# A change to a kernel

A Trainium2 kernel in raw Bass. Each change is traced through the code before it is run; then its result is given, and at the end why.

## The inputs

From the reference program:

~~~python
D_MODEL = 1024
BATCH = 1
SEQ = 512
DEPTH = 1
D_FF = 2816
D_PLE = 256
D_GMLP = D_MODEL
N_SGU_GROUPS = 4
CHUNK = 128
D_POOL = D_MODEL
POOL_WINDOWS = (2, 4, 8, 16)
N_POOL_GROUPS = len(POOL_WINDOWS)
D_IN = 2 * D_GMLP + D_POOL + 2 * D_MODEL
EPS = 1e-6
PLE_DIM = 256
D_MIX = D_MODEL
HEAD_DIM = 64
RMS_EPS = 1e-6
CONV_W = D_MIX // 4
CONV_K = 3
NSA_HEADS = 6
NSA_KV_HEADS = 2
NSA_GROUP = NSA_HEADS // NSA_KV_HEADS
NSA_W = NSA_HEADS * HEAD_DIM
NSA_KV_W = NSA_KV_HEADS * HEAD_DIM
CMP_BLOCK = 32
CMP_STRIDE = 16
SLC_BLOCK = 64
SLC_TOPK = 16
WIN = 512
Q_BLOCK = 128
FORCE_SCORE = 1e4
DIL_PAIRS = ((128, 1), (512, 4), (2048, 16))
DIL_HEADS_PER_PAIR = 2
DIL_HEADS = DIL_HEADS_PER_PAIR * len(DIL_PAIRS)
DIL_W = DIL_HEADS * HEAD_DIM
DIL_BLOCK = 128
IN_SIZES = ((CONV_W,) * 4
            + (NSA_W,) + (NSA_KV_W,) * 6
            + (NSA_HEADS * 3, NSA_W)
            + (DIL_W,) * 4)
D_IN_2 = sum(IN_SIZES)
_drawn_inputs = setup_inputs
def setup_inputs(seed=0):
    out = dict(first_inputs(seed))
    for name, value in second_inputs(seed + 1).items():
        if name != "x":
            out[name + "_2"] = value
    return out
def setup_inputs(seed=0):
    import zlib
    import numpy as np
    out = dict(_drawn_inputs(seed))
    spreads = {}
    factors = {'ffn1_pre_g': 4.346,
     'ffn1_post_g': 6.114,
     'mix_pre_g': 3.965,
     'sgu_norm_g': 23.774,
     'sgu_b': 8.0,
     'pool_scale': 6.094,
     'mix_post_g': 4.649,
     'ffn2_pre_g': 7.28,
     'ffn2_post_g': 8.0,
     'ple_pre_g': 8.0,
     'ple_post_g': 5.193,
     'norm_mix_2': 3.697,
     'conv_b_2': 34.098,
     'cmp_pe_2': 3.257,
     'p_2': 4.297,
     'w_ple_gate_2': 6.116,
     'w_ple_proj_2': 4.275}
    for name, (base, spread) in spreads.items():
        noise = np.random.default_rng([zlib.crc32(name.encode()), seed]).standard_normal(out[name].shape)
        drawn = base * np.exp(spread * noise) if base else spread * noise
        out[name] = __import__('jax').numpy.asarray(drawn.astype(out[name].dtype))
    for name, factor in factors.items():
        out[name] = (out[name] * factor).astype(out[name].dtype)
    return out
~~~

## The kernel

This version passes the check below. Parts that the changes do not touch are left out, as marked.

~~~python
from contextlib import ExitStack
import concourse.bass as bass
from concourse import mybir
F32 = mybir.dt.float32
F32R = mybir.dt.float32r
BF16 = mybir.dt.bfloat16
ALU = mybir.AluOpType
ACT = mybir.ActivationFunctionType
AX = mybir.AxisListType.X
T = 512
D = 1024
KD = D // 128
# ... lines 13 to 15 left out
SLOTS = 4
# ... lines 17 to 22 left out
        self.sem, self.at, self.n = sem, {}, 0
    def event(self, key, by=1):
        self.n += by
        self.at[key] = self.n
        return self.sem, by
class Idle:
    def then_inc(self, sem, by):
        return self
class Engine:
    def __init__(self, e):
        self.e, self.met = e, {}
    def wait_ge(self, signal, key):
# ... lines 35 to 42 stand in the diff
        return self.e.activation(*a, **kw) if self.e else Idle()
    def tensor_copy(self, *a):
        return self.e.tensor_copy(*a) if self.e else Idle()
    def tensor_tensor(self, *a):
        return self.e.tensor_tensor(*a) if self.e else Idle()
# ... lines 48 to 65 left out
    def dma_start(self, *a):
        return self.e.dma_start(*a) if self.e else Idle()
# ... lines 68 to 77 left out
def two_blocks(nc, A, out):
    ctx = ExitStack()
    with ctx:
        base, top = 16512, 229344
        place = {"at": base}
        def at(name, shape, dt, offset):
            return nc.alloc_sbuf_tensor_at(name, shape, dt, offset=offset)
# ... lines 85 to 93 left out
        h, _ = sb("h", [128, KD, T], F32)
        xh, _ = sb("xh", [128, KD, T], F32R)
        xl, _ = sb("xl", [128, KD, T], F32R)
        ah, ah_o = sb("ah", [128, KD, T], F32R)
        al, al_o = sb("al", [128, KD, T], F32R)
        bh, bh_o = sb("bh", [128, KD, T], F32R)
        bl, bl_o = sb("bl", [128, KD, T], F32R)
        f, f_o = sb("f", [128, KD, T], F32)
        raw, raw_o = sb("raw", [128, SLOTS, 1024], F32)
        wlo = at("wlo", [128, SLOTS, 1024], F32R, raw_o)
        whi, _ = sb("whi", [128, SLOTS, 1024], F32R)
        act_t, _ = sb("act_t", [128, 4, T], F32)
        tmp_t, _ = sb("tmp_t", [128, 4, T], F32)
        sq_t, sq_o = sb("sq_t", [128, 2, T], F32)
        rpre, _ = sb("rpre", [128, T], F32)
        rtok, _ = sb("rtok", [128, 4], F32)
        m_o = place["at"]
        place["at"] += 12 * 1024
        vnt, vnt_o = sb("vnt", [128, 4, 256], F32)
        ident, _ = sb("ident", [128, 128], F32)
        ones, _ = sb("ones", [128, 128], F32)
        cols, _ = sb("cols", [128, 96], F32)
        half, _ = sb("half", [128, 16], F32)
        mcaus, _ = sb("mcaus", [128, 4, 128], BF16)
        mband, _ = sb("mband", [128, 2, 128], BF16)
        md4, _ = sb("md4", [128, 4, 128], BF16)
        md16, _ = sb("md16", [128, 4, 128], BF16)
        mcmp, _ = sb("mcmp", [128, 4, 31], F32)
        eps, _ = sb("eps", [128, 1], F32)
        inv, _ = sb("inv", [128, 16], F32)
        gates, _ = sb("gates", [128, 4, 18], F32)
        mv, _ = sb("mv", [128, 4, 2], F32)
        bnst, _ = sb("bnst", [128, 4, 2, 6], F32)
        lnr, _ = sb("lnr", [128, 4], F32)
        rows, _ = sb("rows", [96, 128], F32)
        post, _ = sb("post", [128, 16], F32)
        poolw = at("poolw", [128, 4, 2, 256], F32, m_o)
        poolw_lo = at("poolw_lo", [128, 4, 512], F32R, m_o)
# ... lines 132 to 142 stand in the diff
        csum = at("csum", [128, 2, 528], F32, f_o + 8448)
        diff = at("diff", [128, KD, T], F32, bl_o)
        prow = at("prow", [128, 4, 256], F32, bh_o + 6 * 2048)
        qn = at("qn", [128, 3, T], F32, bh_o)
# ... lines 147 to 173 left out
        G = [ctx.enter_context(nc.psum_tensor(f"G{i}", [128, T], F32)) for i in range(4)]
        X = [ctx.enter_context(nc.psum_tensor(f"X{i}", [128, T], F32)) for i in range(4)]
# ... lines 176 to 179 left out
        tmps = [tmp_t[:, i, :] for i in range(4)]
        sqs = [sq_t[:, i, :] for i in range(2)]
        every = []
        def signal(name):
            every.append(Signal(ctx.enter_context(nc.semaphore(name))))
            return every[-1]
# ... lines 186 to 188 left out
        ws_in, sgub_in, poolw_in, p_in = signal("ws_in"), signal("sgub_in"), signal("poolw_in"), signal("p_in")
        w1_in, w2_in, pe_in, out_done = signal("w1_in"), signal("w2_in"), signal("pe_in"), signal("out_done")
        unit_read, acc_done, turned = signal("unit_read"), signal("acc_done"), signal("turned")
        sum_done, spread_done, prep_mm = signal("sum_done"), signal("spread_done"), signal("prep_mm")
        f_turned = signal("f_turned")
# ... lines 194 to 199 stand in the diff
        w_lo, x_lo, h_done, f_scaled = signal("w_lo"), signal("x_lo"), signal("h_done"), signal("f_scaled")
        r_done, diag_dve, rpre_done, mixed = signal("r_done"), signal("diag_dve"), signal("rpre_done"), signal("mixed")
        pt_dve, normed_dve = signal("pt_dve"), signal("normed_dve")
        scaled, h_summed = signal("scaled"), signal("h_summed")
        stored, nm_done, p_scaled = signal("stored"), signal("nm_done"), signal("p_scaled")
        const, gated_done, summed, pool_done = signal("const"), signal("gated_done"), signal("summed"), signal("pool_done")
        units = []
        plan = {}
        end_of = {}
        def add_units(group, pieces_of, nk, wid, ends):
            first = len(units)
            for k0 in range(0, nk, 2):
                units.append((pieces_of(k0, min(2, nk - k0)), min(2, nk - k0), wid))
            plan[group] = (first, nk, wid)
            end_of[len(units) - 1] = (group, ends)
        def plain(w, parts, row0=0):
            def pieces(k0, n):
                o, got = 0, []
                for c0, c1 in parts:
                    src = w[row0 + k0 * 128:row0 + (k0 + n) * 128, c0:c1].rearrange("(k p) c -> p k c", p=128)
                    got.append((0, 128, 0, n, o, c1 - c0, src))
# ... lines 221 to 235 stand in the diff
        ffn_units("ffn1", A["ffn1_w_gate"][0], A["ffn1_w_up"][0], A["ffn1_w_down"][0])
        win = A["w_in"][0]
        halves("v", win, KD, D)
# ... lines 239 to 283 left out
        def wout_pieces(c0):
            def part(p0, p1, k, r0):
                return (p0, p1, k, 1, 0, 512, wout2[r0:r0 + p1 - p0, c0:c0 + 512].rearrange("p (k c) -> p k c", k=1))
            def pieces(k0, n):
                got = []
                for i, k in enumerate(out2_k[k0:k0 + n]):
                    if 2 <= k < 5:
                        got += [part(64 * g, 64 * g + 64, i, 256 + 192 * g + 64 * (k - 2)) for g in range(2)]
                    else:
                        got.append(part(0, 128, i, k * 128))
                return got
# ... lines 295 to 297 left out
        for c in range(2):
            halves("pg2", A["w_ple_gate_2"][0], KD, 0, (c,))
            if c == 0:
                halves("pp2", A["w_ple_proj_2"][0], 2)
# ... lines 302 to 307 stand in the diff
            return whi[:, n % SLOTS, :], wlo[:, n % SLOTS, :]
        colat, r = {}, 0
        for name, n in COLS:
# ... lines 311 to 313 left out
            return cols[:, colat[name] + m:colat[name] + m + 1]
        def tiles_of(hi, lo, key, n=KD, first=0):
            return [(hi[:, first + k, :], lo[:, first + k, :], (key, k)) for k in range(n)]
# ... lines 317 to 326 stand in the diff
                ahead(first + u // 2)
                for ti in range(tiles):
                    if ti in pumps:
                        pump(background)
                    if hooks and (u, ti) in hooks:
                        hooks[u, ti]()
# ... lines 333 to 335 left out
        TURNS = [[DIL + 8 * r_ + p for p in turn] for r_ in range(3) for turn in ((0, 1), (2, 3), (4,), (5,), (6,), (7,))]
# ... lines 337 to 372 left out
        def ft(i, c):
            return ftok[:, i, c * 512:(c + 1) * 512]
        def part(k, half):
# ... lines 376 to 381 stand in the diff
        def tensor(pe):
            background = []
            g_free = [[] for _ in range(4)]
            def ready(signal, key, half):
                pe.wait_ge(signal, (*key, half) if key[0] in HALVED else key)
            def gemm(group, x, tiles, by_token=False, order=None, pumps=(), hooks=None, ks=None, head=False, tail=False, banks=G, by_k=False):
                first, nk, wid = plan[group]
                order = order or list(range(tiles))
# ... lines 390 to 455 left out
            def tail_hooks(st, u):
                return {(u, 3, "mid"): lambda: turn_f(st, 0)}
# ... lines 458 to 467 left out
            def total(st, j, sq, first=False, end=False):
                if first and st in x0_after:
                    pe.wait_ge(rooted, x0_after[st])
                for i in range(4):
                    t = pe.matmul(X[0][:, i:i + 1], sq(i), ones[:, 0:1], first and i == 0, end and i == 3)
                t.then_inc(*sum_done.event((st, j)))
# ... lines 474 to 495 left out
            def prepare():
# ... lines 497 to 511 left out
                for n, d in enumerate((4, 16)):
                    oh = scr[0:d, 1, n * 128:n * 128 + 128]
                    pe.wait_ge(const, ("onehot", n))
                    if n:
                        pe.wait_ge(scaled, "ws")
# ... lines 517 to 532 stand in the diff
            pe.wait_ge(const, "ident")
            fill(2)
            pe.wait_ge(g_in, "g")
            pe.transpose(X[2][:, 0:8], rows[0:8, :], ident[0:8, 0:8]).then_inc(*prep_mm.event("g"))
# ... lines 537 to 540 left out
            hooks = pre_hooks("s0")
# ... lines 542 to 546 left out
            for c in range(2):
                gemm(("v", c), XT["x1"], 4, by_token=True, head=c == 0,
                     hooks=head_hooks("p1", True, pre_hooks("s1")) if c == 0 else None)
# ... lines 550 to 611 left out
            def embed(p, load):
                for k in range(2):
                    pe.wait_ge(p_in, p)
# ... lines 615 to 621 stand in the diff
            ffn("ffn2", XT["x2"], "p3", head_hooks("p2", False, pre_hooks("s2")), (3,), head=True)
            drain(background)
            gemm(("pg", 0), XT["x3"], 4, by_token=True, head=True, hooks=head_hooks("p3", True, pre_hooks("s3")))
            g_free[:] = [[(activated, ("pg", 0, i))] for i in range(4)]
            gemm(("pg", 1), XT["x3"], 4, by_token=True)
            for i in range(4):
                for c in range(2):
                    n = plan["pp", c][0]
                    bank = G[(2 * i + c) % 4]
# ... lines 631 to 635 left out
                    for k in range(2):
                        hi, lo, key = PT["p"][k]
# ... lines 638 to 937 left out
        def scalar(act):
            background = []
            split = {"n": 0, "reach": 0}
            def split_hi():
# ... lines 942 to 947 stand in the diff
                if n == LAST[0]:
                    act.wait_ge(acc_done, (("out2", 1), OUT2_ORDER[1][-1]))
                act.activation(parts_of(n)[0][:, 0:size], raw[:, n % SLOTS, 0:size], ACT.Copy).then_inc(*w_hi.event(n))
            def ahead(n):
                while split["n"] <= min(n + split["reach"], len(units) - 1):
                    split_hi()
            def operand(x, k, src):
                hi, _, key = x[k]
                act.activation(hi, src, ACT.Copy).then_inc(*x_hi.event(key))
            def root_f(st, i, bias=None):
# ... lines 958 to 960 left out
                act.activation(rpost[:, i:i + 1], ss1[:, i:i + 1], ACT.Sqrt, bias=bias0[:, i:i + 1] if bias is None else bias,
                               scale=1.0 / D).then_inc(*rooted.event((st, i)))
            def square_f(st, c, i):
                n = 4 * c + i
                if n > 1:
                    act.wait_ge(squared, (st, (n - 2) // 4, (n - 2) % 4))
                act.activation(sqs[n % 2], ft(i, c), ACT.Square,
                               accum_out=(ss1 if c else ss0)[:, i:i + 1]).then_inc(*squared.event((st, c, i)))
# ... lines 969 to 1023 left out
            def start_hi(k):
                act.wait_ge(h_done, ("x0", k))
                act.wait_ge(scaled, "g")
                act.activation(xh[:, k, :], hs[k], ACT.Copy, scale=col("ffn1_pre_g", k)).then_inc(*x_hi.event(("x0", k)))
            def root(st, key):
                act.wait_ge(sum_done, (st, key))
                act.activation(rtok[:, :], X[0][:, 0:4], ACT.Sqrt, bias=eps[:, 0:1], scale=1.0 / D).then_inc(*rooted.event(st))
            def sqrt_soon():
# ... lines 1032 to 1060 stand in the diff
                    root_f(post, i)
                cross(post, pre, gain, head, factor)
            def split_half(n, kk):
                act.wait_ge(raw_in[n], n)
                act.activation(whi[:, n, kk * 512:(kk + 1) * 512], raw[:, n, kk * 512:(kk + 1) * 512],
                               ACT.Copy).then_inc(*w_hi.event(n if kk else (n, "half")))
# ... lines 1067 to 1440 left out
        def vector(dve):
            background = []
            split = {"n": 0, "reach": 0}
            def split_lo():
                n = split["n"]
# ... lines 1446 to 1451 stand in the diff
            def ahead(n):
                while split["n"] <= min(n + split["reach"], len(units) - 1):
                    split_lo()
            def operand(x, k, src):
                hi, lo, key = x[k]
                dve.wait_ge(x_hi, key)
                dve.tensor_tensor(lo, src, hi.bitcast(F32), ALU.subtract).then_inc(*x_lo.event(key))
            def operand_scaled(x, k, gain):
                hi, lo, key = x[k]
# ... lines 1461 to 1598 left out
            def prepare():
# ... lines 1600 to 1610 left out
                dve.tensor_copy(wst[:, :, :].rearrange("p g s -> p (g s)"), X[2][:, :]).then_inc(*scaled.event("ws"))
# ... lines 1612 to 1614 left out
                for n in range(2):
                    dve.wait_ge(prep_mm, ("onehot", n))
                    dve.tensor_scalar(scr[:, 0, 128 + n * 128:256 + n * 128], X[3 - n][:, n * 128:n * 128 + 128], -1.0, -NEG,
                                      ALU.add, ALU.mult).then_inc(*scaled.event(("md", n)))
# ... lines 1619 to 1632 stand in the diff
                            if g >= 2:
                                dve.wait_ge(gated_done, (name, g - 2, p))
                            elif name == "ffn2" and g == 1:
                                dve.wait_ge(x_lo, ("p", p))
                            dve.wait_ge(rpre_done, st)
                            dve.tensor_tensor(acts[slot], G[p][:, :], rpre[:, :], ALU.mult).then_inc(*scaled.event((name, g, p)))
# ... lines 1639 to 1649 stand in the diff
            def start_lo(k):
                operand_scaled(XT["x0"], k, "ffn1_pre_g")
            dve.wait_ge(prep_mm, "g")
            dve.tensor_copy(cols[:, 0:8], X[2][:, 0:8]).then_inc(*scaled.event("g"))
            dve.wait_ge(scaled, "g")
            def split_half(n, kk):
                dve.wait_ge(w_hi, n if kk else (n, "half"))
# ... lines 1657 to 1802 left out
                dve.tensor_copy(ft(i, c), G[i][:, :]).then_inc(*f_scaled.event(("wo", c, i)))
# ... lines 1804 to 1827 left out
                dve.tensor_copy(rpre[:, :], X[0][:, :]).then_inc(*rpre_done.event("s4"))
# ... lines 1829 to 2164 left out
        def gpsimd(pool):
            background = []
            def ahead(n):
                pass
# ... lines 2169 to 2178 left out
            def pieces(dst, src, sig, key):
                pool.dma_start(dst, src).then_inc(*sig.event(key, 16))
            def prepare():
# ... lines 2182 to 2188 stand in the diff
                                           compare_op=ALU.is_ge, fill=0.0, base=0)
                t.then_inc(*const.event("ws"))
                for t in range(15):
                    k = pool.memset(inv[:, t:t + 1], 1.0 / (t + 1))
                k.then_inc(*const.event("inv"))
# ... lines 2194 to 2211 left out
                for n, d in enumerate((4, 16)):
# ... lines 2213 to 2215 left out
                    pool.affine_select(out=oh, in_=oh, compare_op=ALU.not_equal, fill=1.0, base=0,
                                       pattern=[[0, 128 // d], [1, d]], channel_multiplier=-1).then_inc(*const.event(("onehot", n)))
                yield
                yield
                for n, md in enumerate((md4, md16)):
                    mt = scr[:, 0, 128 + n * 128:256 + n * 128]
                    pool.wait_ge(scaled, ("md", n))
                    for b in range(3):
# ... lines 2224 to 2239 stand in the diff
                               pattern=[[-1, 128]], channel_multiplier=1).then_inc(*const.event("ident"))
            pool.memset(ones[:, :], 1.0).then_inc(*const.event("ones"))
            pool.memset(eps[:, :], EPS).then_inc(*const.event("eps"))
# ... lines 2243 to 2253 left out
            for c in range(2):
                for m in range(4):
                    j = 4 * c + m
                    gi = j // 2
                    lo, src = 0, cpad[:, m, :]
# ... lines 2259 to 2261 left out
                    for n in range(gi + 1):
# ... lines 2263 to 2269 left out
                        src = dst
            for j in range(KD):
                pool.wait_ge(mixed, ("yb", j))
# ... lines 2273 to 2279 stand in the diff
            pool.wait_ge(h_done, ("x4", 7, 1))
            pool.wait_ge(sum_done, ("s4", "acc"))
            pool.memset(stat[:, :], 0.0).then_inc(*const.event("stat"))
            pool.memset(sq_t[:, :, :], 0.0)
            pool.memset(vcs[:, :], 0.0).then_inc(*const.event("zeros"))
# ... lines 2285 to 2298 left out
            for j in range(3):
# ... lines 2300 to 2302 left out
                pool.tensor_tensor(tmps[(0, 1, 3)[j]], acts[j], odil[:, j, :], ALU.mult).then_inc(*gated_done.event(("dz", j)))
            for k in (0, 1, 2, 3, 4, 5, 6, 7):
                pool.wait_ge(x_lo, ("o", k))
            pieces(prow[:, :, :], A["p_2"][0, 0].rearrange("(i p) c -> p i c", p=128), p_in, "p2")
            pieces(grow[:, :], A["norm_final_2"].rearrange("(a c) -> a c", a=1).partition_broadcast(128), gain_in, "gain")
        def sync(sp):
# ... lines 2309 to 2316 stand in the diff
            sp.dma_start(rows[0:8, :], A["ffn1_pre_g"][0].rearrange("(a c) -> a c", c=128)).then_inc(*g_in.event("g", 16))
            for n in range(4):
                sp.dma_start(xrow[:, :, n * 256:(n + 1) * 256],
                             A["x"][0].rearrange("(i p) c -> p i c", p=128)[:, :, n * 256:(n + 1) * 256]).then_inc(*x_in[n].event("x", 16))
                if n < 3:
# ... lines 2322 to 2330 stand in the diff
                            A[name][0].rearrange("(a c) -> a c", c=128)
                        sp.dma_start(rows[colat[name]:colat[name] + n, :], src).then_inc(*row_in.event("rows", 16))
            orow = out[0].rearrange("(i p) c -> p i c", p=128)
            for i in range(4):
                for c in ((1, 0) if i == 3 else (0, 1)):
                    sp.wait_ge(mixed if c else activated, ("out", i))
# ... lines 2337 to 2345 left out
        def _(e):
# ... lines 2347 to 2365 left out
def kernel(**inputs):
# ... lines 2367 to 2377 left out
    for i, (shape, dtype) in enumerate(_OUTS):
        dt = _mybir.dt.from_np(_np.dtype(dtype))
        outs.append(nc.dram_tensor(f"out_{i}_dram", shape, dt, kind="ExternalOutput").ap())
# ... lines 2381 to 2383 left out
~~~

## The check

Each version is built for the chip and then run in the instruction-level simulator with its race detector on. The run must end, and the outputs must be finite and agree with the reference within bounds. A version can fail by a data race, a semaphore race, a deadlock, NaN or inf, wrong values, a read of memory that it has not written, or a refusal by the build. The simulator fills memory that was never written with NaN and refuses most reads of bytes that still belong to an earlier tile.

## Change 1, to the kernel above

~~~diff
--- before.py
+++ after.py
@@ -35,8 +35,8 @@
         if self.e and self.met.get(signal, 0) < signal.at[key]:
             self.met[signal] = signal.at[key]
             self.e.wait_ge(signal.sem, signal.at[key])
-    def matmul(self, out, lhs, rhs, start, stop):
-        return self.e.matmul(out, lhs, rhs, start=start, stop=stop) if self.e else Idle()
+    def matmul(self, out, lhs, rhs, start, stop, onto=False):
+        return self.e.matmul(out, lhs, rhs, start=start, stop=stop, skip_group_check=onto) if self.e else Idle()
     def transpose(self, *a):
         return self.e.transpose(*a) if self.e else Idle()
     def activation(self, *a, **kw):
@@ -132,11 +132,21 @@
         poolw_hi = [at(f"poolw_hi{i}", [128, 2, 512], F32R, o) for i, o in enumerate((sq_o, vnt_o))]
         wst = at("wst", [128, 4, 128], F32, m_o + 8192)
         sgub = at("sgub", [128, 4, 128], F32, m_o + 10240)
-        scr = at("scr", [128, 2, T], F32, bl_o)
+        scr = at("scr", [128, 2, T], F32, m_o)
         gate1 = at("gate1", [128, 4, T], F32, ah_o)
         sqf = at("sqf", [128, 2, 4, 2, 256], F32, f_o)
         acc = sqf[:, :, :, :, :].rearrange("p h b a c -> p h b (a c)")
-        wsr = at("wsr", [128, 4, 128], F32, bh_o)
+        wsr = at("wsr", [128, 4, 128], F32, m_o + 4096)
+        mixh = at("mixh", [128, 3, 7, 256], F32R, ah_o)
+        mixl = at("mixl", [128, 3, 7, 256], F32R, ah_o + 21504)
+        mixr = at("mixr", [128, 4, 256], F32, ah_o + 43008)
+        near = at("near", [128, 2, 2, 1024], F32, ah_o + 47104)
+        near_lo = at("near_lo", [128, 2, 2, 1024], F32R, ah_o + 47104)
+        far = [at(f"far{i}", [128, 1024], F32, o) for i, o in enumerate((sq_o, vnt_o))]
+        far_lo = [at(f"far_lo{i}", [128, 1024], F32R, o) for i, o in enumerate((sq_o, vnt_o))]
+        pemb_hi = at("pemb_hi", [128, 2, T], F32R, m_o)
+        pemb_lo = at("pemb_lo", [128, 2, T], F32R, m_o + 4096)
+        prow1 = at("prow1", [128, 4, 256], F32, m_o + 8192)
         xrow = f[:, :, :].rearrange("p k t -> p (k t)").rearrange("p (i c) -> p i c", i=4)
         vtok = ftok = xrow
         cpad = at("cpad", [128, 4, 528], F32, f_o)
@@ -194,6 +204,7 @@
         sgu_done, pooled_done = signal("sgu_done"), signal("pooled_done")
         score_done, p_turned, o_done = signal("score_done"), signal("p_turned"), signal("o_done")
         cmp_done = signal("cmp_done")
+        down_in, w_summed = [signal(f"down_in{p}") for p in range(3)], signal("w_summed")
         w_hi, x_hi, squared, rooted = signal("w_hi"), signal("x_hi"), signal("squared"), signal("rooted")
         diag_act, activated, taken, exp_done = signal("diag_act"), signal("activated"), signal("taken"), signal("exp_done")
         pt_act, od_done, normed_act = signal("pt_act"), signal("od_done"), signal("normed_act")
@@ -221,15 +232,35 @@
                     o += c1 - c0
                 return got
             return pieces
+        PARTS = ((0, 3), (3, 6), (6, 9), (9, 11))
+        STEPS = (("P1", (0, 1)), ("P2", (0, 1)), ("P5", (0, 1)), ("P1", (2,)), ("P2", (2,)), ("P5", (2,)),
+                 ("P6", (0, 1)), ("P6", (2,)), ("P3", (0, 1)), ("P7", (0, 1)), ("P7", (2,)), ("P3", (2,)),
+                 ("P4", (0, 1)), ("P4", (2,)))
+        LEFT = {"P1": 0, "P2": 1, "P4": 2, "P5": 3, "P6": 4, "P7": 5, "P3": 6}
+        LEFT_OF = {"P1": "a", "P2": "b", "P4": "b", "P5": "s", "P6": "s", "P7": "s", "P3": "s"}
+        RIGHT = {"P1": (0, 0), "P5": (0, 0), "P6": (0, 0), "P4": (0, 0), "P7": (0, 512), "P2": (1, 0), "P3": (1, 512)}
+        SUM_OF = {"P5": "T1", "P6": "T2", "P7": "T3", "P4": "T4"}
+        ADDS_TO = {"P1": (0, 0, 1), "P2": (0, 0, 1), "P6": (0, 1, -1), "P3": (0, 1, 1), "P5": (1, 1, 1), "P7": (1, 1, -1),
+                   "P4": (1, 0, 1)}
+        IN_RING = ("P1", "P2", "P5", "P6")
+        made = {}
         def ffn_units(name, wg, wu, wd):
-            for hf, (g0, g1) in enumerate(((0, 6), (6, 11))):
+            for q, (g0, g1) in enumerate(PARTS):
                 for g in range(g0, g1):
                     c = g * 256
                     add_units((name, "gu", g), lambda k0, n, c=c: plain(wg, [(c, c + 256)])(k0, n) + [
                         (p0, p1, k, m, 256, w, src) for p0, p1, k, m, o, w, src in plain(wu, [(c, c + 256)])(k0, n)],
-                        KD, 512, 3)
+                        KD, 512, 1 if q and g == g0 else 3)
+                if q < 3:
+                    plan[name, "fast", q] = (len(units), None, 512)
+                    for product, pairs in STEPS:
+                        made[len(units)] = (name, q, product, pairs)
+                        if pairs == (2,):
+                            end_of[len(units)] = ((name, "fast", q, product), 1)
+                        units.append((None, len(pairs), 512))
+                    continue
                 for c in range(2):
-                    add_units((name, "dn", hf, c), plain(wd, [(c * 512, c * 512 + 512)], g0 * 256), 2 * (g1 - g0), 512, 3)
+                    add_units((name, "dn", c), plain(wd, [(c * 512, c * 512 + 512)], g0 * 256), 2 * (g1 - g0), 512, 3)
         def halves(name, w, nk, c0=0, cs=(0, 1)):
             for c in cs:
                 add_units((name, c), plain(w, [(c0 + c * 512, c0 + c * 512 + 512)]), nk, 512, 3)
@@ -302,6 +333,35 @@
         LAST = [plan["pp2", c][0] for c in range(2)]
         def read_of(n):
             return (w_lo, n) if n in LAST else (acc_done, end_of[n]) if n in end_of else (unit_read, n)
+        def in_raw(n):
+            return n not in made or made[n][2] in IN_RING
+        def down_block(p, product):
+            row, c = RIGHT[product]
+            return near[:, p, row, c:c + 512] if p < 2 else far[row][:, c:c + 512]
+        def down_source(n):
+            _, _, product, pairs = made[n]
+            row, c = RIGHT[product]
+            return near[:, 0:2, row, c:c + 512] if len(pairs) == 2 else far[row][:, c:c + 512]
+        def ring(tile, n):
+            two = len(made[n][3]) == 2
+            return tile[:, n % SLOTS, :].rearrange("p (a c) -> p a c", a=2) if two else tile[:, n % SLOTS, 0:512]
+        def down_lo(n):
+            _, _, product, pairs = made[n]
+            if product in IN_RING:
+                return ring(wlo, n)
+            row, c = RIGHT[product]
+            return near_lo[:, 0:2, row, c:c + 512] if len(pairs) == 2 else far_lo[row][:, c:c + 512]
+        def down_parts(n, j):
+            _, _, product, pairs = made[n]
+            row, c = RIGHT[product]
+            c0 = slice(j * 512, j * 512 + 512)
+            if product in IN_RING:
+                lo = wlo[:, n % SLOTS, c0]
+            else:
+                lo = near_lo[:, pairs[j], row, c:c + 512] if pairs[j] < 2 else far_lo[row][:, c:c + 512]
+            return whi[:, n % SLOTS, c0], lo
+        def unit_of(name, q, product, p):
+            return plan[name, "fast", q][0] + STEPS.index((product, (2,) if p == 2 else (0, 1)))
         def parts_of(n):
             if n in LAST:
                 return lhi[:, LAST.index(n), :], llo[:, LAST.index(n), :]
@@ -317,10 +377,8 @@
         XT = {s: tiles_of(xh, xl, s) for s in ("x0", "x1", "x2", "x3", "x4", "x5")}
         AT = {s: tiles_of(ah, al, s) for s in ("a", "y", "o")}
         BT = tiles_of(bh, bl, "b")
-        PT = {s: tiles_of(bh, bl, s, 2, 4) for s in ("p", "p2")}
-        HT = {(name, hf): tiles_of(ah, al, (name, hf)) + [(bh[:, k, :], bl[:, k, :], ((name, hf), 8 + k)) for k in range(4)]
-              for name in ("ffn1", "ffn2") for hf in range(2)}
-        GROUPS = ((0, 6), (6, 11))
+        PT = {"p": tiles_of(pemb_hi, pemb_lo, "p", 2), "p2": tiles_of(bh, bl, "p2", 2, 4)}
+        HT = {name: tiles_of(ah, al, name, 4) for name in ("ffn1", "ffn2")}
         def along(group, tiles, ahead, background=None, pumps=(), hooks=None, leave=0):
             first, nk, _ = plan[group]
             for u in range(0, nk - 2 * leave, 2):
@@ -376,6 +434,15 @@
             return hs[k][:, half * 256:(half + 1) * 256]
         def turned_f(k):
             return X[k // 2][:, (k % 2) * 256:(k % 2) * 256 + 256]
+        def freed(name, q, product, t):
+            first = q == 0 and product in ("P1", "P5", "P6", "P4")
+            return taken if first else f_scaled, (name, q, product, t)
+        def added_before(name, q, product, t):
+            if product in ("P2", "P3", "P7"):
+                return freed(name, q, {"P2": "P1", "P3": "P6", "P7": "P5"}[product], t)
+            return freed(name, q - 1, {"P1": "P2", "P6": "P3", "P5": "P7", "P4": "P4"}[product], t)
+        def added_last(name, c, i):
+            return freed(name, 2, (("P2", "P3"), ("P4", "P7"))[i // 2][c], i % 2)
         ss0, ss1, bias0, rpost = (post[:, 4 * n:4 * n + 4] for n in range(4))
         def kept(i, c):
             return (stored if i % 2 else taken, ("h", i, c))
@@ -517,16 +584,48 @@
                     pe.matmul(X[3 - n][:, n * 128:n * 128 + 128], oh, oh, True, True).then_inc(*prep_mm.event(("onehot", n)))
                 yield
             def ffn(name, x, post, hooks, pumps=(), head=False):
-                for hf, (g0, g1) in enumerate(GROUPS):
+                for q, (g0, g1) in enumerate(PARTS):
                     for g in range(g0, g1):
-                        gemm((name, "gu", g), x, 4, order=[0, 2, 1, 3], pumps=pumps if g else (),
+                        gemm((name, "gu", g), x, 4, order=[2, 0, 3, 1] if q and g == g0 else [0, 2, 1, 3], pumps=pumps if g else (),
                              hooks=hooks if g == 0 else None, head=head and g == 0, by_k=name == "ffn1" and g == 0)
                         g_free[:] = [[(scaled, (name, g, m))] for m in range(4)]
+                    if q < 3:
+                        fast(name, q)
+                        continue
                     for c in range(2):
-                        end = hf == 1 and c == 1
-                        gemm((name, "dn", hf, c), HT[name, hf], 4, by_token=True, tail=end,
-                             hooks=tail_hooks(post, 6) if end else None)
-                        g_free[:] = [[(taken if hf == 0 else f_scaled, (name, hf, c, i))] for i in range(4)]
+                        gemm((name, "dn", c), HT[name], 4, by_token=True, tail=c == 1, hooks=tail_hooks(post, 0) if c else None)
+                        g_free[:] = [[(f_scaled, (name, 1, c, i))] for i in range(4)]
+            def fast(name, q):
+                banks = {"P1": G[0:2], "P6": G[0:2], "P7": G[0:2], "P4": G[0:2], "P5": G[2:4], "P3": G[2:4], "P2": X[0:2]}
+                onto = {"P6": "P1", "P7": "P6", "P4": "P7", "P3": "P5"}
+                first = plan[name, "fast", q][0]
+                for step, (product, pairs) in enumerate(STEPS):
+                    n = first + step
+                    pe.wait_ge(w_lo, n)
+                    for j, p in enumerate(pairs):
+                        key = ((name, q), p, LEFT_OF[product])
+                        pe.wait_ge(x_hi, key)
+                        pe.wait_ge(x_lo, key)
+                        w = down_parts(n, j)
+                        for t in range(2):
+                            if p == 0 and product in onto:
+                                pe.wait_ge(*freed(name, q, onto[product], t))
+                            elif p == 0 and product == "P2":
+                                if q:
+                                    pe.wait_ge(*freed(name, q - 1, "P2", t))
+                            elif p == 0:
+                                for sem, v in g_free[t if product == "P1" else 2 + t]:
+                                    pe.wait_ge(sem, v)
+                            for wi, tile in ((0, mixh), (1, mixh), (0, mixl)):
+                                begin = p == 0 and product not in onto and wi == 0 and tile is mixh
+                                end = p == 2 and tile is mixl
+                                m = pe.matmul(banks[product][t][:, :], tile[:, p, LEFT[product], t * 128:(t + 1) * 128], w[wi],
+                                              begin, end, product in onto)
+                            if p == 2:
+                                m.then_inc(*acc_done.event(((name, "fast", q, product), t)))
+                            elif t and p == pairs[-1]:
+                                m.then_inc(*unit_read.event(n))
+                g_free[:] = [[freed(name, q, product, t)] for product in ("P4", "P3") for t in range(2)]
             def fill(n):
                 for _ in range(n):
                     pe.matmul(G[3][:, 0:128], ident[:, :], ident[:, :], True, True)
@@ -615,7 +714,7 @@
                     if k:
                         pe.wait_ge(scaled, (p, 0))
                     for i in range(4):
-                        t = pe.transpose(X[3][:, i * 128:(i + 1) * 128], prow[:, i, k * 128:(k + 1) * 128], ident[:, :])
+                        t = pe.transpose(X[3][:, i * 128:(i + 1) * 128], (prow1 if p == "p" else prow)[:, i, k * 128:(k + 1) * 128], ident[:, :])
                     t.then_inc(*prep_mm.event((p, k)))
                     yield
             background.append(embed("p", None))
@@ -942,6 +1041,16 @@
                 n = split["n"]
                 split["n"] += 1
                 size = units[n][1] * units[n][2]
+                if n in made:
+                    name, q, product, pairs = made[n]
+                    for p in pairs:
+                        if product in SUM_OF:
+                            act.wait_ge(w_summed, (name, q, SUM_OF[product], p))
+                        else:
+                            act.wait_ge(down_in[p], (name, q))
+                    act.wait_ge(*read_of(n - SLOTS))
+                    act.activation(ring(whi, n), down_source(n), ACT.Copy).then_inc(*w_hi.event(n))
+                    return
                 act.wait_ge(raw_in[n % SLOTS], n)
                 if n >= SLOTS:
                     act.wait_ge(*read_of(n - SLOTS))
@@ -1032,29 +1141,62 @@
                 act.wait_ge(const, "eps")
                 act.activation(lnr[:, 0:1], eps[:, 0:1], ACT.Sqrt)
             def ffn(name, post, pre, gain, head, hooks, pumps=(), first=0):
-                for hf, (g0, g1) in enumerate(GROUPS):
+                def left(q, g, piece):
+                    pair, s = g - PARTS[q][0], 2 * (g % 2)
+                    if piece == "a":
+                        act.wait_ge(gated_done, (name, g, 0))
+                        to, src = mixh[:, pair, 0, :], tmps[s][:, 0:256]
+                    elif piece == "b":
+                        act.wait_ge(gated_done, (name, g, 1))
+                        to, src = mixh[:, pair, 1:3, :].rearrange("p a t -> p (a t)"), tmps[s + 1]
+                    else:
+                        act.wait_ge(mixed, (name, g, "S4"))
+                        to, src = (v.rearrange("p a t -> p (a t)") for v in (mixh[:, pair, 3:7, :], mixr[:, :, :]))
+                    act.activation(to, src, ACT.Copy).then_inc(*x_hi.event(((name, q), pair, piece)))
+                def gather(q, product, bank):
+                    half, c, sign = ADDS_TO[product]
+                    for t in range(2):
+                        act.wait_ge(acc_done, ((name, "fast", q, product), t))
+                        act.activation(ft(t + 2 * half, c), bank[t][:, :], ACT.Copy,
+                                       scale=float(sign)).then_inc(*taken.event((name, q, product, t)))
+                for q, (g0, g1) in enumerate(PARTS):
                     for g in range(g0, g1):
                         if g or not first:
                             along((name, "gu", g), 4, ahead, background, pumps if g else (), hooks if g == 0 else None)
+                        if q < 3 and g == g1 - 1:
+                            ahead(plan[name, "fast", q][0])
                         for p in range(2):
                             s = acts[2 * (g % 2) + p]
                             act.wait_ge(scaled, (name, g, p))
                             act.activation(s, s, ACT.Silu).then_inc(*activated.event((name, g, p)))
+                        if q < 3:
+                            left(q, g, "a")
+                            left(q, g, "b")
+                            if g == g1 - 1:
+                                ahead(plan[name, "fast", q][0] + 1)
+                            left(q, g, "s")
+                            continue
                         for p in range(2):
                             act.wait_ge(gated_done, (name, g, p))
-                            operand(HT[name, hf], 2 * (g - g0) + p, tmps[2 * (g % 2) + p])
+                            operand(HT[name], 2 * (g - g0) + p, tmps[2 * (g % 2) + p])
+                    if q < 3:
+                        for step in range(len(STEPS)):
+                            ahead(plan[name, "fast", q][0] + step)
+                            if q == 0:
+                                for after, product, bank in ((4, "P1", G[0:2]), (6, "P5", G[2:4]), (8, "P6", G[0:2])):
+                                    if step == after:
+                                        gather(q, product, bank)
+                        if q == 0:
+                            gather(q, "P4", G[0:2])
+                        continue
                     for c in range(2):
-                        along((name, "dn", hf, c), 4, ahead, leave=hf * c)
-                        if hf and c:
+                        along((name, "dn", c), 4, ahead, leave=c)
+                        if c:
                             sqrt_soon()
                             break
                         for i in range(4):
-                            if hf == 0:
-                                act.wait_ge(acc_done, ((name, "dn", 0, c), i))
-                                act.activation(ft(i, c), G[i][:, :], ACT.Copy).then_inc(*taken.event((name, 0, c, i)))
-                            else:
-                                act.wait_ge(f_scaled, (name, 1, c, i))
-                                square_f(post, c, i)
+                            act.wait_ge(f_scaled, (name, 1, c, i))
+                            square_f(post, c, i)
                 def factor(i):
                     act.wait_ge(f_scaled, (name, 1, 1, i))
                     square_f(post, 1, i)
@@ -1446,6 +1588,14 @@
                 split["n"] += 1
                 size = units[n][1] * units[n][2]
                 dve.wait_ge(w_hi, n)
+                if n in made:
+                    name, q, product, pairs = made[n]
+                    if product == "P3":
+                        for p in pairs:
+                            dve.wait_ge(w_summed, (name, q, "T2", p))
+                            dve.wait_ge(w_summed, (name, q, "T3", p))
+                    dve.tensor_tensor(down_lo(n), down_source(n), ring(whi, n).bitcast(F32), ALU.subtract).then_inc(*w_lo.event(n))
+                    return
                 hi, lo = parts_of(n)
                 dve.tensor_tensor(lo[:, 0:size], raw[:, n % SLOTS, 0:size], hi[:, 0:size].bitcast(F32),
                                   ALU.subtract).then_inc(*w_lo.event(n))
@@ -1619,14 +1769,50 @@
                 yield
             def ffn(name, st, post, pre, gains, head, hooks, pumps=(), first=0):
                 def evict(c, i):
-                    dve.wait_ge(acc_done, ((name, "dn", 1, c), i))
-                    dve.wait_ge(taken, (name, 0, c, i))
+                    dve.wait_ge(acc_done, ((name, "dn", c), i))
+                    dve.wait_ge(*added_last(name, c, i))
                     dve.tensor_tensor(ft(i, c), G[i][:, :], ft(i, c), ALU.add).then_inc(*f_scaled.event((name, 1, c, i)))
-                for hf, (g0, g1) in enumerate(GROUPS):
+                def left_lo(q, g, piece):
+                    pair, s = g - PARTS[q][0], 2 * (g % 2)
+                    key = ((name, q), pair, piece)
+                    dve.wait_ge(x_hi, key)
+                    if piece == "a":
+                        to, src, hi = mixl[:, pair, 0, :], tmps[s][:, 0:256], mixh[:, pair, 0, :]
+                    elif piece == "b":
+                        to, hi = (v[:, pair, 1:3, :].rearrange("p a t -> p (a t)") for v in (mixl, mixh))
+                        src = tmps[s + 1]
+                    else:
+                        to, hi = (v[:, pair, 3:7, :].rearrange("p a t -> p (a t)") for v in (mixl, mixh))
+                        src = mixr[:, :, :].rearrange("p a t -> p (a t)")
+                    dve.tensor_tensor(to, src, hi.bitcast(F32), ALU.subtract).then_inc(*x_lo.event(key))
+                def left_sums(g):
+                    s = 2 * (g % 2)
+                    a11, a21 = tmps[s][:, 0:256], tmps[s][:, 256:512]
+                    a12, a22 = tmps[s + 1][:, 0:256], tmps[s + 1][:, 256:512]
+                    s1, s2, s3, s4 = (mixr[:, k, :] for k in range(4))
+                    dve.wait_ge(gated_done, (name, g, 0))
+                    dve.tensor_tensor(s3, a11, a21, ALU.subtract).then_inc(*mixed.event((name, g, "S3")))
+                    dve.wait_ge(gated_done, (name, g, 1))
+                    dve.tensor_tensor(s1, a21, a22, ALU.subtract).then_inc(*mixed.event((name, g, "S1")))
+                    dve.wait_ge(mixed, (name, g, "S1"))
+                    dve.tensor_tensor(s2, s1, a11, ALU.subtract).then_inc(*mixed.event((name, g, "S2")))
+                    dve.wait_ge(mixed, (name, g, "S2"))
+                    dve.tensor_tensor(s4, s2, a12, ALU.add).then_inc(*mixed.event((name, g, "S4")))
+                def gather(q, product, bank):
+                    half, c, sign = ADDS_TO[product]
+                    for t in range(2):
+                        to = ft(t + 2 * half, c)
+                        dve.wait_ge(acc_done, ((name, "fast", q, product), t))
+                        dve.wait_ge(*added_before(name, q, product, t))
+                        dve.tensor_tensor(to, to, bank[t][:, :],
+                                          ALU.add if sign > 0 else ALU.subtract).then_inc(*f_scaled.event((name, q, product, t)))
+                for q, (g0, g1) in enumerate(PARTS):
                     for g in range(g0, g1):
                         group = (name, "gu", g)
                         if g or not first:
                             along(group, 4, ahead, background, pumps if g else (), hooks if g == 0 else None)
+                        if q < 3 and g == g1 - 1:
+                            ahead(plan[name, "fast", q][0])
                         for p in range(2):
                             slot = 2 * (g % 2) + p
                             dve.wait_ge(acc_done, (group, p))
@@ -1639,11 +1825,29 @@
                             dve.wait_ge(acc_done, (group, 2 + p))
                             dve.tensor_tensor(tmps[slot], G[2 + p][:, :], rpre[:, :],
                                               ALU.mult).then_inc(*scaled.event((name, g, 2 + p)))
+                        if q < 3:
+                            left_lo(q, g, "a")
+                            left_sums(g)
+                            left_lo(q, g, "b")
+                            if g == g1 - 1:
+                                ahead(plan[name, "fast", q][0] + 1)
+                            left_lo(q, g, "s")
+                            continue
                         for p in range(2):
-                            operand(HT[name, hf], 2 * (g - g0) + p, tmps[2 * (g % 2) + p])
+                            operand(HT[name], 2 * (g - g0) + p, tmps[2 * (g % 2) + p])
+                    if q < 3:
+                        for step in range(len(STEPS)):
+                            ahead(plan[name, "fast", q][0] + step)
+                            for after, product, bank in ((4, "P1", G[0:2]), (5, "P2", X[0:2]), (6, "P5", G[2:4]),
+                                                         (8, "P6", G[0:2]), (11, "P7", G[0:2]), (12, "P3", G[2:4])):
+                                if step == after and (q or product in ("P2", "P7", "P3")):
+                                    gather(q, product, bank)
+                        if q:
+                            gather(q, "P4", G[0:2])
+                        continue
                     for c in range(2):
-                        along((name, "dn", hf, c), 4, ahead, leave=hf * c)
-                        if hf and c == 0:
+                        along((name, "dn", c), 4, ahead, leave=c)
+                        if c == 0:
                             for i in range(4):
                                 evict(0, i)
                 cross(post, pre, *gains, head, lambda i: evict(1, i))
@@ -2182,7 +2386,6 @@
                 pieces(wsr[:, :, :], A["sgu_w"][0].rearrange("g t s -> t g s"), ws_in, "ws")
                 pieces(sgub[:, :, :].rearrange("p g t -> p (g t)"),
                        A["sgu_b"].rearrange("a g t -> a (g t)").partition_broadcast(128), sgub_in, "sgub")
-                pieces(poolw[:, :, :, :], A["pool_w"][0].rearrange("g (k p) d -> p g k d", p=128), poolw_in, "poolw")
                 pool.wait_ge(ws_in, "ws")
                 for g in range(4):
                     t = pool.affine_select(out=wsr[:, g, :], in_=wsr[:, g, :], pattern=[[-1, 128]], channel_multiplier=1,
@@ -2224,16 +2427,36 @@
                         pool.tensor_copy(md[:, b, :], mt)
                     t = pool.affine_select(out=md[:, 3, :], in_=mt, pattern=[[-1, 128]], channel_multiplier=1, **keep)
                 t.then_inc(*const.event("masks"))
+                pool.wait_ge(const, "masks")
+                pool.wait_ge(prep_mm, "ws")
+                pieces(poolw[:, :, :, :], A["pool_w"][0].rearrange("g (k p) d -> p g k d", p=128), poolw_in, "poolw")
                 yield
             def ffn(name, pumps, hooks):
-                for hf, (g0, g1) in enumerate(GROUPS):
+                def total(q, into, p):
+                    to, by, read = {"T1": ("P1", "P7", "P1"), "T2": ("P1", "P3", "P5"), "T3": ("P7", "P3", None),
+                                    "T4": ("P1", "P2", "P6")}[into]
+                    pool.wait_ge(down_in[p], (name, q))
+                    if read:
+                        pool.wait_ge(w_lo, unit_of(name, q, read, p))
+                    else:
+                        pool.wait_ge(w_summed, (name, q, "T1", p))
+                    pool.tensor_tensor(down_block(p, to), down_block(p, to), down_block(p, by),
+                                       ALU.add).then_inc(*w_summed.event((name, q, into, p)))
+                for q, (g0, g1) in enumerate(PARTS):
                     for g in range(g0, g1):
                         along((name, "gu", g), 4, ahead, background, pumps if g else (), hooks if g == 0 else None)
+                        if q < 3 and g == g1 - 1:
+                            total(q, "T1", 0)
+                            total(q, "T1", 1)
                         for p in range(2):
                             slot = 2 * (g % 2) + p
                             pool.wait_ge(activated, (name, g, p))
                             pool.wait_ge(scaled, (name, g, 2 + p))
                             pool.tensor_tensor(tmps[slot], tmps[slot], acts[slot], ALU.mult).then_inc(*gated_done.event((name, g, p)))
+                    if q < 3:
+                        for into, p in (("T2", 0), ("T2", 1), ("T1", 2), ("T3", 0), ("T3", 1), ("T2", 2), ("T3", 2),
+                                        ("T4", 0), ("T4", 1), ("T4", 2)):
+                            total(q, into, p)
             pool.memset(ident[:, :], 0.0).then_inc(*const.event("blank"))
             pool.wait_ge(const, "blank")
             pool.affine_select(out=ident[:, :], in_=ident[:, :], compare_op=ALU.not_equal, fill=1.0, base=0,
@@ -2273,7 +2496,7 @@
                 pool.tensor_tensor(tmps[j % 4], tmps[j % 4], fs[j], ALU.add).then_inc(*gated_done.event(("y", j)))
             pool.wait_ge(x_lo, ("y", 7))
             pool.wait_ge(acc_done, (("ob", 1), 3))
-            pieces(prow[:, :, :], A["p"][0, 0].rearrange("(i p) c -> p i c", p=128), p_in, "p")
+            pieces(prow1[:, :, :], A["p"][0, 0].rearrange("(i p) c -> p i c", p=128), p_in, "p")
             gather_first("s2", "x2")
             ffn("ffn2", (), None)
             gather_first("s3", "x3")
@@ -2309,8 +2532,11 @@
             def send(j):
                 got, nk, wid = units[j]
                 s = j % SLOTS
-                if j >= SLOTS:
-                    sp.wait_ge(*read_of(j - SLOTS))
+                if got is None:
+                    return
+                held = [i for i in range(s, j, SLOTS) if in_raw(i)]
+                if held:
+                    sp.wait_ge(*read_of(held[-1]))
                 v = raw[:, s, 0:nk * wid].rearrange("p (k c) -> p k c", k=nk)
                 for p0, p1, k0, n, o, c, src in got:
                     sp.dma_start(v[p0:p1, k0:k0 + n, o:o + c], src).then_inc(*raw_in[s].event(j, 16))
@@ -2322,9 +2548,25 @@
                     send(n)
                 if n == 0:
                     sp.wait_ge(x_in[0], "x")
+            def send_down(name, q, row):
+                if q:
+                    sp.wait_ge(*read_of(plan[name, "fast", q - 1][0] + len(STEPS) - 1))
+                elif name == "ffn1":
+                    sp.wait_ge(squared, ("s0", 3))
+                else:
+                    sp.wait_ge(acc_done, (("wo", 1), 3))
+                    sp.wait_ge(squared, ("p2", 1, 3))
+                r0 = PARTS[q][0] * 256 + row * 128
+                p = row // 2
+                to = near[:, p, row % 2, :] if p < 2 else far[row % 2][:, :]
+                sp.dma_start(to, A[name + "_w_down"][0][r0:r0 + 128, :]).then_inc(*down_in[p].event((name, q), 16))
+            down_after = {plan[name, "gu", PARTS[q][0]][0] + 4 + row: (name, q, row)
+                          for name in ("ffn1", "ffn2") for q in range(3) for row in range(6)}
             sp.wait_ge(prep_mm, "g")
             for j in range(3, len(units)):
                 send(j)
+                if j in down_after:
+                    send_down(*down_after[j])
                 if j == 8:
                     for name, n in COLS:
                         src = A[name][0].rearrange("k (a c) -> (k a) c", c=128) if name == "conv_w_2" else \
~~~

### Trace

1. Hunks in order.
   - `matmul` gains `onto`, passed as `skip_group_check`.
   - `scr` and `wsr` move to `m_o`. New aliases are `mixh`, `mixl`, `mixr`, `near` at `ah_o`, `far` at `sq_o`/`vnt_o`, and `pemb_*`/`prow1` at `m_o`.
   - Semaphores `down_in0..2` and `w_summed` are added.
   - FFN units: four `PARTS`, with 14 made units after each of the first three.
   - Helpers, `PT`/`HT` and the `freed`/`added_*` keys change.
   - PE gets `fast` on G[0:4] and X[0:2]. ACT gets made splits, `left` and `gather`. DVE gets in-place low parts, `left_sums` and `gather`.
   - Pool gets `total`, and its poolw load moves later. SP gets `held` and `send_down`.

2. Space. `ah`..`bl` are 4 × 16384 = 65536 B if placed in sequence. `mixh` takes 3·7·256·4 = 21504 and `mixl` ends at 43008. `mixr` ends at 47104 and `near` (2·2·1024·4 = 16384) at 63488, so it fits. Each `far` is 4096 B, equal to `sq_t` and `vnt`. `prow1` ends at m_o+12288, exactly the reserved 12 KiB. Nothing grows.

3. Algebra. The tiles are [ff, tokens], so `tmps[s]` holds A11|A21 and `tmps[s+1]` holds A12|A22. The sums are S1=A21−A22, S2=S1−A11, S3=A11−A21, S4=S2+A12. Pool makes T1=B11+B12, T2=T1+B22, T3=B12+B22, T4=T2+B21. Are the signs right?
   - C12 = P5+P3−(P1+P6). Here P6 = S1T1+S1B22−A11T1−A11B22, leaving A11B12+A12B22.
   - C22 = P5−(P1+P6+P7) = A21B12+A22B22.
   - C21 = P1+P6+P7+P4 = A21(T2−T3)+A22(T4−T2) = A21B11+A22B21.
   - C11 = P1+P2.
   
   `ADDS_TO` and `onto` give exactly these. `LEFT` places A12,A22 at 1:3 and S1..S4 at 3:7. The values are right.

4. Rows: `r0 = PARTS[q][0]*256 + row*128`, p=row//2, half row%2. Row 5 of q=2 is 6·256+640, ending at 2304 = 9·256, where the plain part starts. Its two groups give nk=4 and reach 2816.

5. PSUM accumulation. P1 begins with start at p=0, wi=0, `mixh`, and ends at p=2. P6 then runs without start on the same bank. The Trainium skill's PSUM page says such a matmul adds where the written bit is set, and `first_mm` clears it. Nothing else starts on G[0:2] until the next gate/up group, so P6, P7 and P4 accumulate. P3 onto P5 is the same. Engine reads lie between: P6 waits `freed(P1,t)`, P7 waits P6, P4 waits P7, P3 waits P5. Each is signalled by the gather itself, so no bank collision arises there.

6. Bank entry and exit. P1 and P5 wait `g_free[t]` and `g_free[2+t]`, the `scaled` events of the last group. P2 at q=0 has no wait. X[1] was last copied into `rpre` by DVE, and `scaled` follows `rpre_done`, which precedes `gated_done` and the `x_hi` that PE meets, so X[1] closes. For q≥1 it waits on the earlier P2 gather. Background use of X is printed on X[2] and X[3]; lines 497 to 511 are left out. After `fast`, P4/P3 guard G, and `[2,0,3,1]` ends on tile 1, matching `ends` = 1.

7. Gather order into `f`. At q=0 ACT writes P1, P5, P6 and P4 first, as copies. DVE adds P2 after P1, P7 after P5, P3 after P6, each through `taken`. At q=1, P1 waits f_scaled of P2(q0), P5 of P7, P6 of P3, and P4 waits taken P4(q0). `added_last` maps (c,i//2): (0,0) P2, (1,0) P3, (0,1) P4, (1,1) P7, the last writer of each quarter. The copy with scale −1 for P6 matches its sign.

8. Deadlock, first trip: F=12, units 12..25. Step 0 is split before SiLU of g=2. It waits `down_in[0]`, `down_in[1]` and unit 8. SP sends rows after units 4..9, none of which needs the made units. Pool T1 p0,p1 wait w_lo of step 0, which DVE makes before its evacuations. Step 2 waits T1. T2 p0 waits w_lo step 2; T1 p2 waits step 3; T3 needs T1; T2 p2 waits step 5; T4 waits steps 6 and 7. Consumers are steps 5, 6, 7, 8, 9 and 12, all later than what they need. The ACT/DVE gathers at 4, 5, 6, 8, 11 and 12 await PE steps 3, 4, 5, 7, 10 and 11, whose w_lo is already issued. No cycle for small `reach`; its assignments are left out.

9. In-place low parts. P3's low part overwrites B22 only after T2 and T3 for those pairs. P7's overwrites B12 after T3, itself after T1. P4's overwrites B11 after T4, and T4 waits w_lo of P6. B11 → T1 waits w_lo of P1, and T2 waits P5's. Could Pool overwrite B11 under ACT? w_lo follows w_hi, so both reads are over. B21 is never overwritten.

10. Ring. Steps 8 to 13 leave `raw` untouched. For j=F+14, `held[-1]` is F+6 (P6), whose w_lo sits in that raw slot, and SP waits its `unit_read`. For j=F+16 it is F+4 (P2, pair 2), keyed on `acc_done` index 1 by `end_of`. `whi` is guarded by `read_of(n-SLOTS)` in both ACT paths.

11. `down_in[p]` takes two 16s per q. Waits ask for 32, 64, 96, and the next pair is issued only after P4 of q−1 ends, so no increment can be mistaken.

12. `mixr` is one buffer. DVE's S writes for g+1 follow `left_lo(...,"s")`, which waited ACT's read. `mixh` for q+1 is written after a gate/up group that PE runs after `fast`; matmuls complete in program order. `HT` at q=3 closes likewise.

13. `far` over `sq_t`/`vnt`. For ffn1, rows 4 and 5 follow `send(8)`, after unit 4 was read; PE has finished group 0 and its hooks, and SP has waited `squared` ("s0", 3). For ffn2, `wo` and `squared p2` are waited. Tail squares at q=3 come after `fast` q=2. `poolw_hi` also lies there; its split is in left-out lines, but it already shared bytes with `sq_t` and `vnt`, whose tail use is after ffn1's parts.

14. Prepare. `poolw` now overlaps `scr` and `wsr`. Its DMA waits `const masks`, after PE's onehot reads and DVE's `md` writes through `scaled md`, and `prep_mm ws`, after PE's reads of `wsr`. `wst` and `sgub` at +8192 stay clear.

15. Embedding. `prow1` overwrites `wst`/`sgub`. Its DMA waits `x_lo ("y",7)`, past the gating stage. `pemb_*` replaces `poolw_lo` after the pool products. Second-block aliases at `m_o` are left out. The tail hook moves to u=0, the last unit not left when nk=4, as u=6 was of 10.

16. Weighing. No printed line leads to a fault. The riskiest new access is Pool's in-place sum over weights that ACT and DVE are splitting, closed by `pool.wait_ge(w_lo, unit_of(...))`. Unseen lines on X use and `m_o` aliases leave some risk. The forecast is a pass.

Verdict before the run: it passes the check (chance of passing: 77 in 100).

### Result

The version passed the check. It also gave the right result on a Trainium2 chip.

## Why change 1 passed

A near version failed with a data race:

~~~text
RaceCondition: Single-core race (core 0)
WRITE(raw_57) without proper synchronization with prior op READ(wlo_58) which is PE instruction #559, but this WRITE is only synchronized with PE instructions through #557. The current op is SDMA packets on HWDGE queue of SP (qSPDynamicHW) engines 0,1,2,3,4,5,6,7,8,9,10,11,12,13,14,15 (#65 on engine 0).
Prior Instruction I-6722 :  PE Matmult out=[dt.float32@G1_set:[[512, 128], [1, 512]]] in=[dt.float32r@xh_50_set+3072:[[4096, 128], [1, 512]], dt.float32r@wlo_58_set+1152:[[4096, 128], [1, 128]]] start_tensor_calc=False stop_tensor_calc=False tile_size=(128, 128) tile_position=(0, 0) 
[cut]
~~~

From that version to this one:

~~~diff
--- before.py
+++ after.py
@@ -251,5 +251,5 @@
                     add_units((name, "gu", g), lambda k0, n, c=c: plain(wg, [(c, c + 256)])(k0, n) + [
                         (p0, p1, k, m, 256, w, src) for p0, p1, k, m, o, w, src in plain(wu, [(c, c + 256)])(k0, n)],
-                        KD, 512, 3)
+                        KD, 512, 1 if q and g == g0 else 3)
                 if q < 3:
                     plan[name, "fast", q] = (len(units), None, 512)
~~~

The easiest place to break is ring-slot reuse after the first gate/up group of a later part. There PE uses `order=[2, 0, 3, 1] if q and g == g0`, so tile 1 is the last reader of the group's last unit. `read_of(n)` turns that unit into one wait, `(acc_done, end_of[n])`, whose tile index is the `ends` argument. SP then refills `raw`, which shares bytes with `wlo`; ACT's wait before refilling `whi` uses the same function. The line `KD, 512, 1 if q and g == g0 else 3` makes the wait name tile 1, and by the code's in-order PE stream that covers all four tiles.

The near version always passed 3. Tile 3 is third in the new order, so the wait could be met with tile 1's matmuls still to come. The message fits: the `raw` write is ordered only through PE instruction #557, while #559, a matmul into `G1` (tile 1), still reads `wlo`. That `ends` value is the only difference between the versions.

The deciding rule comes from the code: the slot-release wait must cover the last tile in issue order that reads the slot. The Trainium skill's TensorE page supports it, as matmuls start and complete in program order.

The trace in hindsight. The forecast was right. Step 6 decided it with "`[2,0,3,1]` ends on tile 1, matching `ends` = 1"; step 10 followed the `raw` waits past the made units, but the trace then named Pool's sums as riskiest and gave this line one clause.

Step 8 is incomplete where it says "Consumers are steps 5, 6, 7, 8, 9 and 12": steps 10, 11 and 13 also consume sums (T3; T2 and T3; T4, each for pair 2). They too come after what they need.

Step 11 counts `ffn1` only: the semaphores are shared, so `ffn2` waits for 128, 160 and 192, and its first pair is issued after the `wo` and `squared` waits instead. Step 6 argued X[1] only; P2 also uses X[0]. Steps 6, 8, 13 and 15 leaned on left-out lines; the pass leaves no fault there in the simulated run, and the chip result was right.

To carry over. When a change reorders the output tiles of a group, check that the event which frees its operand slot covers the tile now issued last, and that every refiller of that slot waits on it, itself or through another engine's signal.
